# A change to a kernel

A Trainium2 kernel in Tile. Each change is traced through the code before it is run; then its result is given, and at the end why.

## The inputs

From the reference program:

~~~python
D_MODEL = 1024
BATCH = 1
SEQ = 512
DEPTH = 1
DEC_BATCH = 8
DEC_SEQ = 1
PAST_LEN = 4096
PAGE_SIZE = 128
N_RET_HEADS = 4
RET_DK = 256
RET_DV = 512
RET_QK = N_RET_HEADS * RET_DK
RET_V = N_RET_HEADS * RET_DV
CHUNK = 128
ROPE_BASE = 10000.0
CONV_CH = D_MODEL
CONV_WIDTH = 31
CONV_STATE = CONV_WIDTH - 1
D_FF = -(-(8 * D_MODEL) // (3 * 256)) * 256
EPS = 1e-6
SPLITS = [RET_QK, RET_QK, RET_V, RET_V, CONV_CH, CONV_CH, D_MODEL, D_MODEL]
D_IN = sum(SPLITS)
SPLIT_IDX = [int(v) for v in np.cumsum(SPLITS)[:-1]]
kernel_name = "retention_conformer_parallel_decoder_step"
_first_inputs = setup_inputs
_narrow_inputs = setup_inputs
~~~

The reference program's inputs, by name, type and shape:

~~~text
x_prompt: float32 [1, 512, 1024]
x_sample: float32 [8, 1, 1024]
c_prompt: float32 [1, 1024]
c_sample: float32 [8, 1024]
state_ret: float32 [1, 8, 4, 256, 512]
state_conv: float32 [1, 8, 30, 1024]
w_in: float32 [1, 1024, 10240]
w_ada: float32 [1, 1024, 6144]
b_ada: float32 [1, 6144]
g_pre1: float32 [1, 1024]
g_post1: float32 [1, 1024]
g_pre2: float32 [1, 1024]
g_post2: float32 [1, 1024]
conv_w: float32 [1, 31, 1024]
conv_b: float32 [1, 1024]
conv_ln_g: float32 [1, 1024]
conv_ln_b: float32 [1, 1024]
w_conv_out: float32 [1, 1024, 1024]
ret_gn_g: float32 [1, 2048]
w_ret_out: float32 [1, 2048, 1024]
w_out: float32 [1, 1024, 1024]
w_ffn_gate: float32 [1, 1024, 2816]
w_ffn_up: float32 [1, 1024, 2816]
w_ffn_down: float32 [1, 2816, 1024]
~~~

## The kernel

This version passes the check below. Parts that the changes do not touch are left out, as marked.

~~~python
from collections import deque
import numpy as np
import concourse.bass as bass
import concourse.tile as tile
from concourse import mybir
F32 = mybir.dt.float32
F32R = mybir.dt.float32r
I32 = mybir.dt.int32
AF = mybir.ActivationFunctionType
ALU = mybir.AluOpType
AX = mybir.AxisListType
PSUM = bass.MemoryType.PSUM
DRAM = bass.MemoryType.DRAM
P = 128
D = 1024
KT = 8
L = 512
NB = 8
T = L + NB
HT = T // 2
NH = 4
DK = 256
DV = 512
CW = 31
CS = CW - 1
DFF = 2816
NF = DFF // P
PAST = 4096
EPS = 1e-6
# ... lines 30 to 35 stand in the diff
V_CW = 120
V_GDEC = 368
V_COLS = 384
C_ONE = 128
C_SEL = 256
C_COLS = 265
def log_gamma():
    f = np.float32
    return np.log(f(1.0) - np.exp(np.linspace(np.log(f(1.0 / 32.0)), np.log(f(1.0 / 512.0)), NH, dtype=f)))
# ... lines 45 to 50 stand in the diff
    def __init__(self, k, src, shape, split=True):
        self.k, self.src, self.shape, self.want_split = k, src, list(shape), split
        self.raw = self.hi = self.lo = None
    def load(self):
        self.raw = self.k.t4(self.shape)
        self.k.nc.sync.dma_start(self.raw, self.src)
    def split(self):
        if self.want_split:
            self.hi, self.lo = self.k.split(self.raw, self.shape, late=self.k.late_w)
            self.raw = None
class Ctx:
    def __init__(self, tc, pools):
        self.tc, self.nc = tc, tc.nc
        self.big, self.mid, self.small, self.acc, self.ps, self.dram = pools
# ... lines 65 to 67 left out
        self.hq, self.lq = deque(), deque()
# ... lines 69 to 72 left out
    def t4(self, shape, dt=F32):
        return self._t(self.big, shape, dt, "T4")
    def t2(self, shape, dt=F32):
        return self._t(self.mid, shape, dt, "T2")
    def sm(self, shape, tag, dt=F32):
        return self._t(self.small, shape, dt, tag)
    def pacc(self):
        return self._t(self.acc, [P, 2, 512], F32, "acc")
    def pps(self):
        return self._t(self.ps, [P, 512], F32, "ps")
# ... lines 83 to 92 left out
    def add(self, out, a, b):
        self.tt(out, a, b, ALU.add)
    def sub(self, out, a, b):
        self.tt(out, a, b, ALU.subtract)
    def mul(self, out, a, b):
        self.tt(out, a, b, ALU.mult)
    def stt(self, out, a, s, b, op0, op1):
        self.dve(out, extra=40)
        self.nc.vector.scalar_tensor_tensor(out=out, in0=a, scalar=s, in1=b, op0=op0, op1=op1)
    def ts(self, out, a, s1, s2, op0, op1=None):
        self.dve(out, rate=1.92, extra=60)
        if op1 is None:
            self.nc.vector.tensor_scalar(out, a, s1, None, op0=op0)
        else:
            self.nc.vector.tensor_scalar(out, a, s1, s2, op0=op0, op1=op1)
    def act(self, out, a, func, bias=None, scale=None):
        kw = {}
        if bias is not None:
            kw["bias"] = bias
        if scale is not None:
            kw["scale"] = scale
        self.nc.scalar.activation(out, a, func, **kw)
    def copy(self, out, a):
        self.nc.scalar.copy(out, a)
    def split(self, raw, shape, tiles=None, late=None):
        if tiles is None:
            tiles = (self.t4(shape, F32R), self.t4(shape, F32R))
        hi, lo = tiles
        self.copy(hi, raw)
        if late is None:
            late = self.late
        late.append(lambda: self.sub(lo, raw, hi.bitcast(F32)))
        return hi, lo
# ... lines 126 to 128 left out
    def rsqrt(self, m, alloc):
        i1 = alloc(I32)
        self.ts(i1, m.bitcast(I32), 1, None, ALU.logical_shift_right)
        y = alloc(F32)
        self.ts(y.bitcast(I32), i1, -1.0, MAGIC, ALU.mult, ALU.add)
        a = alloc(F32)
        for _ in range(3):
            self.mul(a, y, y)
            self.stt(a, a, -0.5, m, ALU.mult, ALU.mult)
            self.stt(y, a, 1.5, y, ALU.add, ALU.mult)
        return y
    def rsqrt_tasks(self, q, ps_ap, n, out):
        b = {}
        def f0():
# ... lines 143 to 147 left out
            self.ts(y.bitcast(I32), i1, -1.0, MAGIC, ALU.mult, ALU.add)
            b["m"], b["y"], b["a"] = m, y, self.t2([P, n])
        def it(last):
            def f():
                m, y, a = b["m"], b["y"], b["a"]
                self.mul(a, y, y)
                self.stt(a, a, -0.5, m, ALU.mult, ALU.mult)
                self.stt(y, a, 1.5, y, ALU.add, ALU.mult)
                if last:
                    out["r"] = y
            return f
        self.task(q, 800, f0)
        for i in range(3):
            self.task(q, 1100, it(i == 2))
    def mm(self, out, w, x, start, stop):
        self.nc.tensor.matmul(out, lhsT=w, rhs=x, start=start, stop=stop)
    def task(self, q, cost, fn, tag=None):
        q.append((cost, fn, tag))
    def flush(self, q, tag):
        while any(t[2] == tag for t in q):
            q.popleft()[1]()
    def background(self):
        while True:
            q = self.hq if self.hq else self.lq
            if not q or self.dve_t + (0 if q is self.hq else q[0][0]) > self.pe_t:
# ... lines 173 to 175 left out
    def run(self, items, dma_ahead, split_ahead):
        pieces, first = [], {}
        for i, it in enumerate(items):
            for p in it.pieces:
                if p not in first:
                    first[p] = len(pieces)
                    pieces.append(p)
        loaded = done = 0
        tops = [max([first[p] for p in it.pieces], default=-1) + 1 for it in items]
# ... lines 185 to 191 stand in the diff
            fresh = done < tops[i]
            while done < min(len(pieces), want):
                pieces[done].split()
                done += 1
            if fresh:
                self.settle(self.late_w)
            if it.pre:
                it.pre()
                self.settle(self.late)
            it.pe()
            self.pe_t += it.cost
            self.background()
# ... lines 204 to 209 stand in the diff
            self.settle(self.late_w)
            self.settle(self.late)
def layer_body(tc, ins, outs):
    nc = tc.nc
    with tc.tile_pool(name="big", bufs=T4_BUFS) as big, tc.tile_pool(name="mid", bufs=T2_BUFS) as mid, \
            tc.tile_pool(name="small", bufs=1) as small, \
            tc.tile_pool(name="acc", bufs=2, space=PSUM) as acc, \
            tc.tile_pool(name="ps", bufs=4, space=PSUM) as ps, \
            tc.tile_pool(name="dram", bufs=1, space=DRAM) as dram, tc.manual_schedule():
        emit(Ctx(tc, (big, mid, small, acc, ps, dram)), ins, outs)
def halves(ap2d):
    return ap2d.rearrange("p (a b) -> p a b", a=2)
def emit(k, ins, outs):
    nc = k.nc
    mul, add, sub = k.mul, k.add, k.sub
    vec = k.sm([P, V_COLS], "vec")
    cst = k.sm([P, C_COLS], "cst")
    cT = k.sm([P, KT, 9], "cT")
    nc.scalar.dma_start(cT, ins["cT"])
    nc.gpsimd.dma_start(vec, ins["vec"])
    nc.gpsimd.dma_start(cst, ins["cst"])
    ident = cst[:, 0:P]
    ones = cst[:, C_ONE:C_ONE + P]
    sel = cst[:18, C_SEL:C_SEL + 9]
    mod = k.sm([P, 48, 9], "mod")
    X = []
    for p in range(4):
        x = k.t4([P, 2, T])
        nc.sync.dma_start(x, ins["xT"][:, 2 * p:2 * p + 2, :])
        X.append(x)
    cs32 = k.sm([P, KT, 9], "cs32")
    k.act(cs32, cT, AF.Silu)
    cs = k.sm([P, KT, 18], "cs", F32R)
    k.copy(cs[:, :, 0:9].bitcast(F32R), cs32)
    sub(cs[:, :, 9:18], cs32, cs[:, :, 0:9].bitcast(F32))
    def ada_src(blk, i):
        return ins["w_ada"][blk, i]
# ... lines 247 to 253 left out
        def post():
            o = blk * 4
            add(mod[:, o:o + 4, :], pe.t.rearrange("p (a b) -> p a b", b=16)[:, 0:4, 0:9],
                vec[:, V_BADA + o:V_BADA + o + 4].unsqueeze(2).to_broadcast([P, 4, 9]))
        return Item(pe, post, cost=1800)
    def ada_item(blk, native=False):
        pcs = [Piece(k, ada_src(blk, i), [P, 2, 512], split=not native) for i in range(4)]
        box = {}
        def post():
            e = k.t2([P, 512])
            n = 9 if native else 18
            k.copy(e[:n, :], box["ps"][:n, :])
            box["e"] = e
        def step(i):
            def pe():
                if i == 0:
                    box["ps"] = k.pps()
                t = box["ps"]
                pc = pcs[i]
                for c in range(2):
                    kt = 2 * i + c
                    if native:
                        k.mm(t[:9, :], cs32[:, kt, :], pc.raw[:, c, :], kt == 0, kt == KT - 1)
                    else:
                        k.mm(t[:18, :], cs[:, kt, :], pc.hi[:, c, :], kt == 0, False)
                        k.mm(t[:18, :], cs[:, kt, :], pc.lo[:, c, :], False, kt == KT - 1)
            return Item(pe, post if i == 3 else None, [pcs[i]], 1720 if native else 870)
        return [step(i) for i in range(4)] + [ada_finish(blk, lambda: box["e"], 9 if native else 18)]
    def fold(t, n, out=None):
        o = out if out is not None else k.t2([P, n])
        add(o, t[:, 0, :], t[:, 1, :])
        return o
    def rms_scale(ps_ap, n):
        m = k.t2([P, n])
        k.ts(m, ps_ap, 1.0 / D, EPS, ALU.mult, ALU.add)
        return k.rsqrt(m, lambda dt: k.t2([P, n], dt))
    box = {}
    def x_stats():
        sq = []
        for p in range(4):
            s = k.t4([P, 2, T])
            k.act(s, X[p], AF.Square)
# ... lines 296 to 299 left out
        box["sum"] = fold(sq[0], T)
    def col_sum_pe(src, dst, scale_cost=0):
        def pe():
            t = k.pacc()
            box[dst] = t
            for a in range(2):
                k.mm(t[:, a, :HT], ones, box[src][:, a * HT:(a + 1) * HT], True, True)
        return pe
    def x_stats_post():
# ... lines 309 to 345 stand in the diff
                    k.mm(t[:, a, :HT], wh, xh, kt == 0, False)
                    k.mm(t[:, a, :HT], wh, xl, False, False)
                for a in sides:
                    xh, _ = xin(S, kt, a)
                    k.mm(t[:, a, :HT], wl, xh, False, kt == n - 1)
        return pe
    def gemm(src, S, post, n=KT, sides=(0, 1), piece=None):
# ... lines 353 to 359 stand in the diff
        return t[:, :, :HT]
# ... lines 361 to 378 stand in the diff
            def f():
                mul(h2[i], h2[i], w[:, 15 * i:15 * i + 15].unsqueeze(3).to_broadcast([P, 15, KT, NB]))
            return f
        def rd(i):
            def f():
                k.dve(h2[i])
                nc.vector.tensor_reduce(out=scv if i == 0 else red, in_=h2[i].rearrange("p t k b -> p k b t"),
                                        op=ALU.add, axis=AX.X)
                if i == 1:
                    add(scv, scv, red)
                    add(scv, scv, vec[:, V_CB:V_CB + 8].unsqueeze(2).to_broadcast([P, KT, NB]))
            return f
# ... lines 391 to 397 stand in the diff
            return vec[:, c:c + 1]
        def first():
            conv[p] = k.t4([P, 2, T])
            c, g = conv[p], glu[p]
            for s in range(2):
                j = 2 * p + s
                k.ts(c[:, s, 0:L], g[:, s, 0:L], wcol(s, 0), vec[:, V_CB + j:V_CB + j + 1], ALU.mult, ALU.add)
                k.stt(c[:, s, L:T], g[:, s, L:T], wcol(s, 0), scv[:, j, :], ALU.mult, ALU.add)
        def tap(sh):
            def f():
                c, g = conv[p], glu[p]
                for s in range(2):
                    k.stt(c[:, s, sh:L], g[:, s, 0:L - sh], wcol(s, sh), c[:, s, sh:L], ALU.mult, ALU.add)
                if sh == CW - 1:
                    del glu[p]
            return f
# ... lines 414 to 440 stand in the diff
    retacc = {}
    hd = [dict() for _ in range(NH)]
    def head_kq(h):
        d = hd[h]
        res = []
        for nm, base in (("k", 8 + 2 * h), ("q", 2 * h)):
            def post0(t, nm=nm):
                raw = k.t4([P, 2, T])
                tb = k.t2([P, T])
                mul(halves(raw[:, 0, :]), pv(t), cos)
                mul(halves(tb), pv(t), sin)
                d[nm + "raw"], d[nm + "tb"] = raw, tb
            def post1(t, nm=nm):
                raw, tb = d[nm + "raw"], d[nm + "tb"]
                tcr = k.t2([P, T])
                mul(halves(tcr), pv(t), sin)
                mul(halves(raw[:, 1, :]), pv(t), cos)
                sub(raw[:, 0, :], raw[:, 0, :], tcr)
                add(raw[:, 1, :], raw[:, 1, :], tb)
                d[nm] = k.split(raw, [P, 2, T])
                if nm == "q":
                    pr = k.sm([P, 2, NB], "qkprod")
                    mul(pr, d["qraw"][:, :, L:T], d["kraw"][:, :, L:T])
                    qs = k.sm([P, NB], "qkp")
                    add(qs, pr[:, 0, :], pr[:, 1, :])
                    d["qkp"] = qs
            res.append(gemm(win(base), H, post0))
            res.append(gemm(win(base + 1), H, post1))
        return res
    def head_rows(h):
        d = hd[h]
        def pe():
            t, u = k.pps(), k.pps()
            d["rows_ps"], d["qk_ps"] = t, u
            for i, nm in enumerate(("qraw", "kraw")):
                for dt in range(2):
                    nc.tensor.transpose(t[:NB, i * DK + dt * P:i * DK + (dt + 1) * P], d[nm][:, dt, L:T], ident)
            k.mm(u[:, 0:NB], ones, d["qkp"], True, True)
        def post():
            r = k.t2([P, 512])
            k.copy(r[:NB, :], d["rows_ps"][:NB, :])
            nc.gpsimd.dma_start(qk_rows[h], r[:NB, :].rearrange("b (i d) -> b i d", i=2))
            q16 = k.sm([P, NB], "qk16")
            k.ts(q16, d["qk_ps"][:, 0:NB], 1.0 / 16.0, None, ALU.mult)
            d["qk16"] = q16
        return Item(pe, post, cost=900)
# ... lines 487 to 499 left out
            def f():
                if b + 2 < NB:
                    load(b + 2)
                for vt in range(4):
                    junk = k.t2([P, DK])
                    k.dve_t += 345
                    nc.vector.tensor_tensor_reduce(out=junk, in0=s0[b][:, vt, :], in1=d["qb", b // 4][:, b % 4, :],
                                                   op0=ALU.mult, op1=ALU.add, scale=1.0, scalar=0.0,
                                                   accum_out=d["y0"][:, vt, b:b + 1])
                del s0[b]
# ... lines 510 to 520 left out
    def sample_gn1(h):
# ... lines 522 to 533 left out
        def post():
            red = k.sm([P, NB], "sg_r")
            k.dve_t += 120
            nc.vector.tensor_reduce(out=red, in_=vb(d["sps"][:, 0:4 * NB].rearrange("p (v b) -> p v b", v=4)),
                                    op=ALU.add, axis=AX.X)
            k.stt(d["sy"], red.unsqueeze(1).to_broadcast([P, 4, NB]), -1.0 / DV, d["sy"], ALU.mult, ALU.add)
            sq = k.sm([P, 4, NB], "sg_t")
            mul(sq, d["sy"], d["sy"])
            d["ssq"] = sq
        return Item(pe, post, cost=430, pre=pre)
    def sample_gn2(h):
# ... lines 545 to 549 left out
        def post():
            red = k.sm([P, NB], "sg_r")
            k.dve_t += 120
            nc.vector.tensor_reduce(out=red, in_=vb(d["sps"][:, 0:4 * NB].rearrange("p (v b) -> p v b", v=4)),
                                    op=ALU.add, axis=AX.X)
            k.ts(red, red, 1.0 / DV, EPS, ALU.mult, ALU.add)
            cnt = [0]
            def al(dt):
                cnt[0] += 1
                return k.sm([P, NB], f"sg_n{cnt[0]}", dt)
            r = k.rsqrt(red, al)
            mul(d["sy"], d["sy"], r.unsqueeze(1).to_broadcast([P, 4, NB]))
            mul(d["sy"], d["sy"], vec[:, V_GN + 4 * h:V_GN + 4 * h + 4].unsqueeze(2).to_broadcast([P, 4, NB]))
        return Item(pe, post, cost=430)
    def head_v(h):
        d = hd[h]
        d["v"] = {}
        res = []
        for vt in range(4):
            def post(t, vt=vt):
                if vt % 2 == 0:
                    d["v"][vt // 2] = k.t4([P, 2, T])
                v = d["v"][vt // 2]
                k.copy(halves(v[:, vt % 2, :]), pv(t))
                k.copy(vsm[:, h, vt, :], v[:, vt % 2, L:T])
            res.append(gemm(win(16 + 4 * h + vt), H, post))
        return res
    def head_kt(h):
# ... lines 578 to 585 left out
        def post():
            hi, lo = k.t4([P, 4, DK], F32R), k.t4([P, 4, DK], F32R)
            for jt in range(4):
                src = d["kt_ps"][jt // 2][:, (jt % 2) * DK:(jt % 2 + 1) * DK]
                g = vec[:, V_GDEC + 4 * h + jt:V_GDEC + 4 * h + jt + 1]
                k.act(hi[:, jt, :], src, AF.Copy, scale=g)
                k.late.append(lambda jt=jt, src=src, g=g: k.stt(lo[:, jt, :], src, g, hi[:, jt, :].bitcast(F32),
                                                                ALU.mult, ALU.subtract))
            d["kd"] = (hi, lo)
        return Item(pe, post, cost=900)
    def head_scores(h):
        d = hd[h]
        d["P"] = {}
        res = []
# ... lines 600 to 602 left out
        for jt in range(4):
# ... lines 604 to 616 left out
            def post(jt=jt, o=o):
                n = L - jt * P
                if jt % 2 == 0:
                    d["P"][jt // 2] = (k.t4([P, 2, L], F32R), k.t4([P, 2, L], F32R))
                hi, lo = d["P"][jt // 2]
                r = k.t2([P, L])
                mul(r[:, :n], d["s_ps"][:, o:o + n], d["D"][:, :n])
                c = slice(jt * P, L)
                k.split(r[:, :n], None, (hi[:, jt % 2, c], lo[:, jt % 2, c]))
            res.append(Item(pe, post, cost=6 * (L - i0) * 0.42, pre=pre if jt == 0 else None))
        return res
    def head_vt(h):
        d = hd[h]
        d["V"] = {}
        res = []
        for jt in range(4):
# ... lines 633 to 638 left out
            def post(jt=jt):
                if jt % 2 == 0:
                    d["V"][jt // 2] = (k.t4([P, 2, DV], F32R), k.t4([P, 2, DV], F32R))
                hi, lo = d["V"][jt // 2]
                k.split(d["v_ps"], None, (hi[:, jt % 2, :], lo[:, jt % 2, :]))
            res.append(Item(pe, post, cost=440))
        return res
    def head_g(h):
        d = hd[h]
        d["g"] = {}
        res = []
        for vt in range(4):
            def post(t, vt=vt):
                if vt % 2 == 0:
                    d["g"][vt // 2] = k.t4([P, 2, T])
                k.act(halves(d["g"][vt // 2][:, vt % 2, :]), pv(t), AF.Silu)
            res.append(gemm(win(32 + 4 * h + vt), H, post))
        return res
    def head_y(h):
# ... lines 658 to 660 left out
        res = []
        mv = k.sm([P, 4, 2], "gn_mv")
        for it in range(4):
# ... lines 664 to 674 left out
            def post(it=it):
# ... lines 676 to 690 left out
                for i in range(4):
                    if i % 2 == 0:
                        d["y"][i // 2] = k.t4([P, 2, DV])
                    k.act(d["y"][i // 2][:, i % 2, :], d["y_ps"][i], AF.Identity, bias=nb[:, i:i + 1],
                          scale=r[:, i:i + 1])
# ... lines 696 to 711 left out
        def post():
            s = k.t4([P, 2, DV])
            k.copy(s, d["st_ps"])
            nc.gpsimd.dma_start(outs["ret_p"][h].rearrange("t p v -> p t v"), s)
        return Item(pe, post, cost=5200)
    def head_yt(h):
        d = hd[h]
        d["gated"] = []
        res = []
# ... lines 721 to 727 left out
            def post(vt=vt):
                g = d["g"][vt // 2]
                s = vt % 2
                gn = vec[:, V_GN + 4 * h + vt:V_GN + 4 * h + vt + 1]
                k.stt(g[:, s, 0:L], d["yt_ps"], gn, g[:, s, 0:L], ALU.mult, ALU.mult)
                mul(g[:, s, L:T], g[:, s, L:T], d["sy"][:, vt, :])
                if s == 1:
                    d["gated"].append(k.split(g, [P, 2, T]))
            res.append(Item(pe, post, cost=440))
        return res
    def head_out(h):
        d = hd[h]
        res = []
        for i in range(4):
            pc = Piece(k, ins["w_ret_out"][h, i], [P, 2, 4, P])
            for s in range(2):
                m = 2 * i + s
                holder = {}
                def pe(pc=pc, s=s, holder=holder):
                    gemm_pe(lambda kt: (pc.hi[:, s, kt, :], pc.lo[:, s, kt, :]), 4, d["gated"], holder)()
                def post(m=m, holder=holder):
                    if h == 0:
                        if m % 2 == 0:
                            retacc[m // 2] = k.t4([P, 2, T])
                        k.copy(halves(retacc[m // 2][:, m % 2, :]), pv(holder["t"]))
                    else:
                        r = halves(retacc[m // 2][:, m % 2, :])
                        add(r, pv(holder["t"]), r)
# ... lines 756 to 770 left out
        k.task(k.lq, 620, f3, tag=key)
    def ln_mean():
        def post():
# ... lines 774 to 776 left out
            for p in range(4):
                def f(p=p):
                    sub(conv[p], conv[p], m.unsqueeze(1).to_broadcast([P, 2, T]))
                    s = k.t4([P, 2, T])
                    k.act(s, conv[p], AF.Square)
                    sq[p] = s
# ... lines 783 to 787 left out
                if p:
                    k.task(k.lq, 1150, g)
            def fin():
                box["lnv"] = fold(sq[0], T)
            k.task(k.lq, 620, fin, tag="lnv")
        return Item(col_sum_pe("lns", "lm"), post, cost=870, pre=lambda: k.flush(k.lq, "lns"))
    CO = []
    def ln_var():
        def post():
            t = box["lv"]
            b = {}
            def f0():
                m = k.t2([P, T])
                k.ts(halves(m), pv(t), 1.0 / D, EPS, ALU.mult, ALU.add)
                b["r"] = k.rsqrt(m, lambda dt: k.t2([P, T], dt))
            f0()
            for p in range(4):
                def f(p=p):
                    c = conv[p]
                    mul(c, c, b["r"].unsqueeze(1).to_broadcast([P, 2, T]))
                    for s in range(2):
                        kt = 2 * p + s
                        k.act(c[:, s, :], c[:, s, :], AF.Silu, bias=vec[:, V_LNB + kt:V_LNB + kt + 1],
                              scale=vec[:, V_LNG + kt:V_LNG + kt + 1])
                def g(p=p):
                    CO.append(k.split(conv[p], [P, 2, T]))
                    del conv[p]
                k.task(k.lq, 1150, f)
                k.task(k.lq, 1150, g, tag="co" if p == 3 else None)
        return Item(col_sum_pe("lnv", "lv"), post, cost=870, pre=lambda: k.flush(k.lq, "lnv"))
    def interleave(*seqs):
        out = []
        for grp in zip(*seqs):
            for g in grp:
                out += g if isinstance(g, list) else [g]
        return out
    for h in range(NH):
# ... lines 825 to 841 stand in the diff
        box2 = {}
        def go():
            s0, kb = box2["s0"], box["kb", h, b // 4]
            kv = k.t4([P, 4, DK])
            for vt in range(4):
                k.act(kv[:, vt, :], kb[:, b % 4, :], AF.Copy, scale=vsm[:, h, vt, b:b + 1])
            def fin():
                k.stt(s0, s0, GAMMA[h], kv, ALU.mult, ALU.add)
                nc.gpsimd.dma_start(outs["ret_s"][h, b], s0)
            k.late.append(fin)
        def load():
            if b % 4 == 0:
                box["kb", h, b // 4] = bcast_rows(h, 1, b // 4)
            box2["s0"] = k.t4([P, 4, DK])
            nc.gpsimd.dma_start(box2["s0"], ins["sret"][h, b])
# ... lines 857 to 859 left out
    def with_states(seq, limit, step=1):
        out = []
        start = ns[0]
        def state_item(i):
# ... lines 864 to 871 left out
            return Item(pe)
        for n, it in enumerate(seq):
            out.append(it)
            if n % step == 0 and ns[0] < limit:
                out.append(state_item(ns[0]))
                ns[0] += 1
        return out
    sgr = {}
    def gr_item(j):
        def post(t):
            if j % 2 == 0:
                sgr[j // 2] = k.t4([P, 2, T])
            k.act(halves(sgr[j // 2][:, j % 2, :]), pv(t), AF.Sigmoid)
# ... lines 885 to 891 stand in the diff
    for j in range(KT):
        def post_c(t, j=j):
            g = k.t2([P, T])
            k.act(halves(g), pv(t), AF.Sigmoid)
            box["sgc"] = g
        def post_o(t, j=j):
            p, s = j // 2, j % 2
            mc = k.t2([P, T])
            mul(halves(mc), pv(t), halves(box["sgc"]))
            r = retacc[p][:, s, :]
            mul(r, r, sgr[p][:, s, :])
            add(r, r, mc)
            if s == 1:
                MG.append(k.split(retacc[p], [P, 2, T]))
                del retacc[p], sgr[p]
        merge.append(gemm(win(72 + j), H, post_c))
        it = gemm(ins["w_conv_out"][j], CO, post_o)
        if j == 0:
            it.pre = lambda: k.flush(k.lq, "co")
        merge.append(it)
    fill = deque(it for b in range(4, 10) for it in ada2[b])
    def filled(seq, n):
        out = []
        for it in seq:
            out.append(it)
            if it.pieces:
# ... lines 918 to 920 left out
        return out
    items += filled(seq, 1)
    items += with_states(filled(merge, 1), 12, 3)
    items += fill
    fill.clear()
    MX = {}
    XR = []
    run2 = {}
    GT = k.sm([P, KT, 9], "GT")
# ... lines 930 to 953 stand in the diff
            x = k.t4([P, 2, T])
            nc.gpsimd.dma_start(x, ins["xT"][:, 2 * p:2 * p + 2, :])
            XR.append(x)
    def sum_pe(key, a):
# ... lines 958 to 973 stand in the diff
            src = box["sp"]
# ... lines 975 to 990 stand in the diff
            src = box["sp"]
            b = {}
            def pair(p):
                def f():
                    t = k.t2([P, 2, HT])
                    mul(t, side(XR[p], a), b["r"].unsqueeze(1).to_broadcast([P, 2, HT]))
                    n = HT if a == 0 else L - HT
                    for s in range(2):
                        kt = 2 * p + s
                        k.act(t[:, s, :n], t[:, s, :n], AF.Identity, bias=mod[:, 24 + kt, 0:1],
                              scale=AM2[:, kt, 0:1])
                        if a == 1:
                            mul(t[:, s, n:], t[:, s, n:], AM2[:, kt, 1:9])
                            add(t[:, s, n:], t[:, s, n:], mod[:, 24 + kt, 1:9])
                    if a == 0:
                        H2.append((k.t4([P, 2, T], F32R), k.t4([P, 2, T], F32R)))
                    hi, lo = H2[p]
                    k.split(t, None, (side(hi, a), side(lo, a)))
                return f
            k.rsqrt_tasks(k.hq, src[:, :HT], HT, b)
            for p in range(4):
                k.task(k.hq, 1300, pair(p), tag=f"pre2_{a}" if p == 3 else None)
        return post
    def gains():
        mul(GT, mod[:, 16:24, :], vec[:, V_POST1:V_POST1 + 8].unsqueeze(2).to_broadcast([P, KT, 9]))
        scale_of(AM2, V_PRE2, 32)
# ... lines 1017 to 1023 stand in the diff
    for j in range(KT):
        items.append(wout(j, (0,)))
    wb = [wout(j, (1,)) for j in range(KT)]
    items += wb[:1]
    items.append(Item(sum_pe("mix", 0), post1(0), cost=220))
    items += wb[1:7]
    items.append(Item(sum_pe("x1", 0), pre2(0), cost=220, pre=hflush("post1_0")))
    items += wb[7:]
    items += ada2[10]
    items.append(Item(sum_pe("mix", 1), post1(1), cost=220))
    ACT = {}
    NLAG = 4
    def ffn(f, sides, pcs):
        def post_g(t):
            g = k.t2([P, T])
            if len(sides) == 2:
                k.act(halves(g), pv(t), AF.Silu)
            else:
                k.act(side(g, sides[0]), t[:, sides[0], :HT], AF.Silu)
            box["sg"] = g
        def post_u(t):
            p, s = f // 2, f % 2
            if p not in ACT:
                ACT[p] = (k.t4([P, 2, T], F32R), k.t4([P, 2, T], F32R))
            hi, lo = ACT[p]
            g = box["sg"]
            if len(sides) == 2:
                mul(halves(g), pv(t), halves(g))
                k.split(g, None, (hi[:, s, :], lo[:, s, :]))
            else:
                a = sides[0]
                mul(side(g, a), t[:, a, :HT], side(g, a))
                k.split(side(g, a), None, (side(hi[:, s, :], a), side(lo[:, s, :], a)))
        return [gemm(None, H2, post_g, sides=sides, piece=pcs[0]),
                gemm(None, H2, post_u, sides=sides, piece=pcs[1])]
    fpc = [(Piece(k, ins["w_gate"][f], [P, KT, P]), Piece(k, ins["w_up"][f], [P, KT, P])) for f in range(NF)]
    for f in range(NLAG):
# ... lines 1061 to 1065 left out
            items += ada2[11]
        if f == 1:
            items.append(Item(sum_pe("x1", 1), pre2(1), cost=220, pre=hflush("post1_1")))
    for f in range(NLAG):
        its = ffn(f, (1,), fpc[f])
        if f == 0:
            its[0].pre = hflush("pre2_1")
        items += its
    items += with_states([it for f in range(NLAG, NF) for it in ffn(f, (0, 1), fpc[f])], len(us))
# ... lines 1075 to 1081 stand in the diff
                if c == 0:
                    holder["t"] = k.pacc()
                t = holder["t"]
                for i in range(pc.shape[1]):
                    kt = 8 * c + i
                    for a in sides:
                        xh, xl = xin(ACT, kt, a)
                        k.mm(t[:, a, :HT], pc.hi[:, i, :], xh, kt == 0, False)
                        k.mm(t[:, a, :HT], pc.hi[:, i, :], xl, False, False)
                    for a in sides:
                        k.mm(t[:, a, :HT], pc.lo[:, i, :], xin(ACT, kt, a)[0], False, kt == NF - 1)
            res.append(Item(pe, (lambda: post(holder["t"])) if c == len(pcs) - 1 else None, [pc],
                            pc.shape[1] * 3 * 111 * len(sides)))
        return res
# ... lines 1096 to 1113 stand in the diff
    for m in range(KT - 2):
        items += down(m, (0, 1), dp[m])
    items += down(6, (0,), dp[6])
    items += down(7, (0,), dp[7])
    items += down(6, (1,), dp[6])
# ... lines 1119 to 1125 stand in the diff
             "w_out", "w_gate", "w_up", "w_down"]
_OUT_SHAPES = {
    "yT": (P, KT, T),
    "ret_p": (NH, 2, P, DV),
    "ret_s": (NH, NB, P, 4, DK),
    "conv_p": (P, KT, CS),
    "conv_s": (P, CS, KT, NB),
}
def _layouts(i):
    f = np.float32
    a = {n: np.asarray(v) for n, v in i.items()}
    xcat = np.concatenate([a["x_prompt"].reshape(L, D), a["x_sample"].reshape(NB, D)], 0)
    ccat = np.concatenate([a["c_prompt"].reshape(1, D), a["c_sample"].reshape(NB, D)], 0)
    def fm(m):
        return m.reshape(-1, KT, P).transpose(2, 1, 0)
# ... lines 1141 to 1147 left out
    gdec = np.stack([np.exp(lg[h] * (f(L - 1) - (jt * P + n))) for h in range(NH) for jt in range(4)], 1).astype(f)
    cw = a["conv_w"][0].T.reshape(KT, P, CW).transpose(1, 0, 2).reshape(P, KT * CW)
    vec = np.concatenate([col(a[nm][0]) for nm in ("g_pre1", "g_post1", "g_pre2", "g_post2", "conv_b", "conv_ln_g",
# ... lines 1151 to 1157 left out
    pos = np.concatenate([np.arange(L), np.full(NB, PAST)]).astype(f)
    ang = inv[:, None] * pos[None, :]
    rope = np.stack([np.cos(ang), np.sin(ang)], 1).astype(f)
    df = np.arange(L)[None, :] - np.arange(P)[:, None]
# ... lines 1162 to 1188 left out
def kernel(**inputs):
# ... lines 1190 to 1194 left out
    ins = {n: nc.dram_tensor(n, v.shape, mybir.dt.from_np(v.dtype), kind="ExternalInput").ap()
           for n, v in arrays.items()}
    outs = {n: nc.dram_tensor(n, s, F32, kind="ExternalOutput").ap() for n, s in _OUT_SHAPES.items()}
# ... lines 1198 to 1201 left out
~~~

## The check

Each version is built for the chip and then run in the instruction-level simulator with its race detector on. The run must end, and the outputs must be finite and agree with the reference within bounds. A version can fail by a data race, a semaphore race, a deadlock, NaN or inf, wrong values, a read of memory that it has not written, or a refusal by the build. The simulator fills memory that was never written with NaN and refuses most reads of bytes that still belong to an earlier tile. Tile gives a tile its slot at its first write; tiles of one tag take their slots in the order in which the code first writes them, while other ready work may be reordered; a deadlock over slots is found when the kernel is built.

## Change 1, to the kernel above

~~~diff
--- before.py
+++ after.py
@@ -30,6 +30,8 @@
 MAGIC = float(0x5F3759DF)
 T4_BUFS = 44
 T2_BUFS = 7
+DMA_AHEAD = 2
+SPLIT_AHEAD = 8000.0
 V_PRE1, V_POST1, V_PRE2, V_POST2, V_CB, V_LNG, V_LNB = (8 * i for i in range(7))
 V_GN = 56
 V_BADA = 72
@@ -45,6 +47,7 @@
 LOG_GAMMA = log_gamma()
 GAMMA = [float(np.exp(np.float32(v))) for v in LOG_GAMMA]
 class Item:
+    after = None
     def __init__(self, pe, post=None, pieces=(), cost=0.0, pre=None):
         self.pe, self.post, self.pieces, self.cost, self.pre = pe, post, list(pieces), cost, pre
 class Piece:
@@ -185,7 +188,13 @@
         top = 0
         for i, it in enumerate(items):
             top = max(top, tops[i])
-            want = max(top + split_ahead, max(tops[i:i + 2]))
+            want = max(top, max(tops[i:i + 2]))
+            t, j = 0.0, i + 1
+            while j < len(items) and t < split_ahead:
+                if tops[j]:
+                    want = max(want, min(tops[j], top + 3))
+                t += items[j].cost
+                j += 1
             while loaded < min(len(pieces), want + dma_ahead):
                 pieces[loaded].load()
                 loaded += 1
@@ -204,6 +213,8 @@
             if it.post:
                 self.dve_t = max(self.dve_t, self.pe_t)
                 it.post()
+            if it.after:
+                it.after()
             self.dve_t = max(self.dve_t, self.pe_t - 2000.0)
             if self.late and not self.late_w and self.lq:
                 self.lq.popleft()[1]()
@@ -309,37 +320,47 @@
         t = box["xs"]
         m = k.t2([P, T])
         k.ts(halves(m), t[:, :, :HT], 1.0 / D, EPS, ALU.mult, ALU.add)
-        r = k.rsqrt(m, lambda dt: k.t2([P, T], dt))
-        for p in range(4):
-            mul(X[p], X[p], r.unsqueeze(1).to_broadcast([P, 2, T]))
+        box["r"] = k.rsqrt(m, lambda dt: k.t2([P, T], dt))
     AM = k.sm([P, KT, 9], "AM")
     def scale_of(dst, gcol, mcol):
         g = vec[:, gcol:gcol + 8].unsqueeze(2).to_broadcast([P, KT, 9])
         k.stt(dst, mod[:, mcol:mcol + 8, :], 1.0, g, ALU.add, ALU.mult)
     H = []
-    def make_h():
+    def scale_x():
         scale_of(AM, V_PRE1, 8)
+        r = box["r"]
         for p in range(4):
+            xs = X[p][:, :, L:T]
+            mul(xs, xs, AM[:, 2 * p:2 * p + 2, 1:9])
             for s in range(2):
-                kt = 2 * p + s
-                xs = X[p][:, s, L:T]
-                mul(xs, xs, AM[:, kt, 1:9])
-                add(xs, xs, mod[:, kt, 1:9])
-                if s == 0:
-                    k.act(X[p][:, s, 0:L], X[p][:, s, 0:L], AF.Identity, bias=mod[:, kt, 0:1], scale=AM[:, kt, 0:1])
-                else:
-                    k.ts(X[p][:, s, 0:L], X[p][:, s, 0:L], AM[:, kt, 0:1], mod[:, kt, 0:1], ALU.mult, ALU.add)
-            H.append(k.split(X[p], [P, 2, T]))
-        X.clear()
+                k.stt(X[p][:, s, 0:L], X[p][:, s, 0:L], AM[:, 2 * p + s, 0:1], r[:, 0:L], ALU.mult, ALU.mult)
+            mul(xs, xs, r[:, L:T].unsqueeze(1).to_broadcast([P, 2, NB]))
+    def shift_x(ps):
+        def f():
+            for p in ps:
+                x = X[p]
+                hi, lo = k.t4([P, 2, T], F32R), k.t4([P, 2, T], F32R)
+                kt = 2 * p
+                add(x[:, :, L:T], x[:, :, L:T], mod[:, kt:kt + 2, 1:9])
+                for s in range(2):
+                    k.act(hi[:, s, 0:L], x[:, s, 0:L], AF.Identity, bias=mod[:, kt + s, 0:1])
+                k.copy(hi[:, :, L:T], x[:, :, L:T])
+                for s in range(2):
+                    k.stt(lo[:, s, 0:L], x[:, s, 0:L], mod[:, kt + s, 0:1], hi[:, s, 0:L].bitcast(F32), ALU.add,
+                          ALU.subtract)
+                sub(lo[:, :, L:T], x[:, :, L:T], hi[:, :, L:T].bitcast(F32))
+                H.append((hi, lo))
+        return f
     def xin(S, kt, a):
         hi, lo = S[kt // 2]
         c = slice(a * HT, (a + 1) * HT)
         return hi[:, kt % 2, c], lo[:, kt % 2, c]
-    def gemm_pe(wsrc, n, S, holder, sides=(0, 1)):
+    def gemm_pe(wsrc, n, S, holder, sides=(0, 1), lo=0, hi=None):
         def pe():
-            t = k.pacc()
-            holder["t"] = t
-            for kt in range(n):
+            if lo == 0:
+                holder["t"] = k.pacc()
+            t = holder["t"]
+            for kt in range(lo, n if hi is None else hi):
                 wh, wl = wsrc(kt)
                 for a in sides:
                     xh, xl = xin(S, kt, a)
@@ -353,7 +374,11 @@
         pc = piece or Piece(k, src, [P, n, P])
         holder = {}
         pe = gemm_pe(lambda kt: (pc.hi[:, kt, :], pc.lo[:, kt, :]), n, S, holder, sides)
-        return Item(pe, lambda: post(holder["t"]), [pc], n * 3 * 111 * len(sides))
+        it = Item(pe, lambda: post(holder["t"]), [pc], n * 3 * 111 * len(sides))
+        it.parts = lambda c: [Item(gemm_pe(lambda kt: (pc.hi[:, kt, :], pc.lo[:, kt, :]), n, S, holder, sides, a, b),
+                                   it.post if b == n else None, [pc], (b - a) * 3 * 111 * len(sides))
+                              for a, b in ((0, c), (c, n))]
+        return it
     def win(col):
         return ins["w_in"][col]
     def pv(t):
@@ -361,18 +386,17 @@
     items = []
     ada = {b: ada_item(b, native=True) for b in range(4)}
     ada2 = {b: ada_item(b, native=b >= 10) for b in range(4, 12)}
-    seq = ada[2][:4] + [Item(col_sum_pe("sum", "xs"), x_stats_post, cost=870)] + ada[3][:1] + ada[2][4:] + ada[3][1:4]
-    seq += ada[0][:1] + ada[3][4:] + ada[0][1:4] + ada[1][:1] + ada[0][4:] + ada[1][1:]
+    ada[3][4].after = scale_x
+    ada[0][4].after = shift_x((0, 1))
+    ada[1][4].after = shift_x((2, 3))
     x_stats()
-    items += seq
-    items.append(Item(make_h, None, cost=0))
     scv = k.sm([P, KT, NB], "scv")
     glu = {}
     conv = {}
     def conv_state():
         h2 = [k.t4([P, 15, KT, NB]) for _ in range(2)]
         for i in range(2):
-            nc.gpsimd.dma_start(h2[i], ins["sconv"][:, 15 * i:15 * i + 15])
+            nc.sync.dma_start(h2[i], ins["sconv"][:, 15 * i:15 * i + 15])
         w = vec[:, V_CW:V_CW + KT * CW].rearrange("p (k t) -> p t k", t=CW)
         red = k.sm([P, KT, NB], "cred")
         def go(i):
@@ -391,7 +415,7 @@
         for i in range(2):
             k.task(k.lq, 1100, go(i))
             k.task(k.lq, 1100, rd(i))
-        nc.gpsimd.dma_start(outs["conv_s"][:, 0:CS - 1], ins["sconv"][:, 1:CS])
+        nc.sync.dma_start(outs["conv_s"][:, 0:CS - 1], ins["sconv"][:, 1:CS])
     def conv_pair(p):
         def wcol(s, sh):
             c = V_CW + (2 * p + s) * CW + CS - sh
@@ -414,27 +438,33 @@
         k.task(k.lq, 1300, first)
         for sh in range(1, CW):
             k.task(k.lq, 1300, tap(sh), tag="conv" if sh == CW - 1 else None)
+    csn = k.t4([P, 2, T])
     for j in range(KT):
         def post_a(t, j=j):
             g = k.t2([P, T])
             k.act(halves(g), pv(t), AF.Sigmoid)
             box["sig"] = g
         def post_u(t, j=j):
+            if j == 5:
+                nc.sync.dma_start(csn, ins["rope"])
             if j % 2 == 0:
                 glu[j // 2] = k.t4([P, 2, T])
             g = glu[j // 2]
             mul(halves(g[:, j % 2, :]), pv(t), halves(box["sig"]))
-            if j == 0:
+            if j == 1:
                 conv_state()
             if j % 2:
                 conv_pair(j // 2)
                 p = j // 2
                 nc.gpsimd.dma_start(outs["conv_p"][:, 2 * p:2 * p + 2, :], g[:, :, L - CS:L])
                 nc.gpsimd.dma_start(outs["conv_s"][:, CS - 1, 2 * p:2 * p + 2, :], g[:, :, L:T])
-        items.append(gemm(win(56 + j), H, post_a))
-        items.append(gemm(win(48 + j), H, post_u))
-    csn = k.t4([P, 2, T])
-    nc.gpsimd.dma_start(csn, ins["rope"])
+        ga, gu = gemm(win(56 + j), H, post_a), gemm(win(48 + j), H, post_u)
+        if j == 0:
+            a, u = ga.parts(4), gu.parts(4)
+            items += ada[2][:4] + [Item(col_sum_pe("sum", "xs"), x_stats_post, cost=870)] + ada[3][:2] + ada[2][4:]
+            items += ada[3][2:4] + ada[0][:1] + ada[3][4:] + ada[0][1:] + [a[0], u[0]] + ada[1] + [a[1], u[1]]
+        else:
+            items += [ga, gu]
     cos, sin = halves(csn[:, 0, :]), halves(csn[:, 1, :])
     qk_rows = [k._t(k.dram, [NB, 2, DK], F32, f"rows{h}") for h in range(NH)]
     vsm = k.sm([P, NH, 4, NB], "vsm")
@@ -825,17 +855,17 @@
         kq, vs, gs = head_kq(h), head_v(h), head_g(h)
         y0a, y0b = sample_y0(h)
         if h == 0:
-            items += kq + vs[:1] + [head_rows(h), y0a] + vs[1:] + [y0b]
+            items += kq + vs[:1] + [head_rows(h), y0a] + vs[1:3] + [y0b] + vs[3:]
         else:
             yt, ro = head_yt(h - 1), head_out(h - 1)
-            items += [kq[0], sample_gn2(h - 1), kq[1], kq[2], yt[0], yt[1], kq[3], yt[2], yt[3], vs[0]]
+            items += [kq[0], sample_gn1(h - 1), kq[1], kq[2], sample_gn2(h - 1), kq[3], yt[0], yt[1], vs[0], yt[2],
+                      yt[3]]
             items += [head_rows(h), y0a, vs[1]] + ro[:2] + [vs[2]] + ro[2:4] + [y0b, vs[3]]
             items += ro[4:]
         sc, vt = head_scores(h), head_vt(h)
         if h == 2:
             items.append(Item(lambda: ln_sums("lns")))
         items += [head_kt(h), sc[0], sc[1], gs[0], sc[2], sc[3], gs[1], vt[0], vt[1], gs[2], vt[2], vt[3], gs[3]]
-        items.append(sample_gn1(h))
         items += head_y(h)
         items.append(head_state(h))
     def state_unit(h, b):
@@ -885,7 +915,7 @@
         return gemm(win(64 + j), H, post)
     gr = [gr_item(j) for j in range(KT)]
     yt, ro = head_yt(3), head_out(3)
-    seq = [gr[0], sample_gn2(3), gr[1], yt[0], yt[1], gr[2], yt[2], yt[3], gr[3], ln_mean(), gr[4], gr[5]]
+    seq = [gr[0], sample_gn1(3), gr[1], gr[2], sample_gn2(3), gr[3], yt[0], yt[1], gr[4], yt[2], yt[3], ln_mean(), gr[5]]
     seq += ro[:4] + [ln_var()] + ro[4:] + gr[6:]
     MG = []
     merge = []
@@ -930,24 +960,25 @@
     AM2 = k.sm([P, KT, 9], "AM2")
     def side(ap, a):
         return ap[..., a * HT:(a + 1) * HT]
-    def sum_sq(key, src, a):
-        s = k.t2([P, HT])
-        k.act(s, src, AF.Square)
-        if (key, a) in run2:
-            add(run2[key, a], run2[key, a], s)
-        else:
-            run2[key, a] = s
-    def proj_post(store, key, m, sides):
+    def sq_pair(key, src, a, p, s=None):
+        if s in (None, 0):
+            run2[key, a, p] = k.t2([P, 2, HT])
+        q = run2[key, a, p]
+        k.act(q if s is None else q[:, s, :], src, AF.Square)
+        if s in (None, 1) and 0 < p < 3:
+            add(run2[key, a, 0], run2[key, a, 0], run2.pop((key, a, p)))
+    def proj_post(store, key, m, sides, gain):
         def post(t):
             if m % 2 == 0 and m // 2 not in store:
                 store[m // 2] = k.t4([P, 2, T])
             dst = store[m // 2][:, m % 2, :]
-            if len(sides) == 2:
-                k.copy(halves(dst), pv(t))
-            else:
-                k.copy(side(dst, sides[0]), t[:, sides[0], :HT])
             for a in sides:
-                sum_sq(key, side(dst, a), a)
+                n = HT if a == 0 else L - HT
+                o, q = side(dst, a), t[:, a, :HT]
+                k.act(o[:, :n], q[:, :n], AF.Copy, scale=gain[:, m, 0:1])
+                sq_pair(key, q, a, m // 2, m % 2)
+                if a == 1:
+                    mul(o[:, n:], q[:, n:], gain[:, m, 1:9])
         return post
     def load_x():
         for p in range(4):
@@ -958,16 +989,11 @@
         def pe():
             t = k.pps()
             box["sp"] = t
-            k.mm(t[:, :HT], ones, run2.pop((key, a)), True, True)
+            for i, p in enumerate((0, 3)):
+                q = run2.pop((key, a, p))
+                for s in range(2):
+                    k.mm(t[:, :HT], ones, q[:, s, :], i + s == 0, i + s == 2)
         return pe
-    def apply_gain(dst, t, gain, res, kt, a):
-        if a == 0:
-            k.stt(dst, t, gain[:, kt, 0:1], res, ALU.mult, ALU.add)
-        else:
-            n = L - HT
-            k.stt(dst[:, :n], t[:, :n], gain[:, kt, 0:1], res[:, :n], ALU.mult, ALU.add)
-            mul(t[:, n:], t[:, n:], gain[:, kt, 1:9])
-            add(dst[:, n:], t[:, n:], res[:, n:])
     H2 = []
     def post1(a):
         def post():
@@ -975,16 +1001,14 @@
             b = {}
             def pair(p):
                 def f():
-                    t = side(MX[p], a)
+                    t, x = side(MX[p], a), side(XR[p], a)
                     mul(t, t, b["r"].unsqueeze(1).to_broadcast([P, 2, HT]))
-                    for s in range(2):
-                        apply_gain(side(XR[p][:, s, :], a), t[:, s, :], GT, side(XR[p][:, s, :], a), 2 * p + s, a)
-                    for s in range(2):
-                        sum_sq("x1", side(XR[p][:, s, :], a), a)
+                    add(x, x, t)
+                    sq_pair("x1", x, a, p)
                 return f
             k.rsqrt_tasks(k.hq, src[:, :HT], HT, b)
             for p in range(4):
-                k.task(k.hq, 2200, pair(p), tag=f"post1_{a}" if p == 3 else None)
+                k.task(k.hq, 2000, pair(p), tag=f"post1_{a}" if p == 3 else None)
         return post
     def pre2(a):
         def post():
@@ -1017,7 +1041,7 @@
     load_it = Item(load_x, gains)
     wpc = [Piece(k, ins["w_out"][j], [P, KT, P]) for j in range(KT)]
     def wout(j, sides):
-        return gemm(None, MG, proj_post(MX, "mix", j, sides), sides=sides, piece=wpc[j])
+        return gemm(None, MG, proj_post(MX, "mix", j, sides, GT), sides=sides, piece=wpc[j])
     def hflush(tag):
         return lambda: k.flush(k.hq, tag)
     items.append(load_it)
@@ -1075,7 +1099,7 @@
     Y = {}
     def down(m, sides, pcs):
         holder = {}
-        post = proj_post(Y, "y", m, sides)
+        post = proj_post(Y, "y", m, sides, GT2)
         res = []
         for c, pc in enumerate(pcs):
             def pe(c=c, pc=pc):
@@ -1096,18 +1120,17 @@
     def down_pieces(m):
         return [Piece(k, ins["w_down"][m][:, 8 * i:min(NF, 8 * i + 8), :], [P, min(8, NF - 8 * i), P])
                 for i in range(3)]
+    GT2 = k.sm([P, KT, 9], "GT2")
     def gains2():
-        mul(GT, mod[:, 40:48, :], vec[:, V_POST2:V_POST2 + 8].unsqueeze(2).to_broadcast([P, KT, 9]))
+        mul(GT2, mod[:, 40:48, :], vec[:, V_POST2:V_POST2 + 8].unsqueeze(2).to_broadcast([P, KT, 9]))
     def final(a):
         def post():
             r = rms_scale(box["sp"][:, :HT], HT)
             for p in range(4):
-                t = side(Y[p], a)
+                t, x = side(Y[p], a), side(XR[p], a)
                 mul(t, t, r.unsqueeze(1).to_broadcast([P, 2, HT]))
-                for s in range(2):
-                    x = side(XR[p][:, s, :], a)
-                    apply_gain(x, t[:, s, :], GT, x, 2 * p + s, a)
-                nc.sync.dma_start(outs["yT"][:, 2 * p:2 * p + 2, a * HT:(a + 1) * HT], side(XR[p], a))
+                add(x, x, t)
+                nc.sync.dma_start(outs["yT"][:, 2 * p:2 * p + 2, a * HT:(a + 1) * HT], x)
         return post
     dp = [down_pieces(m) for m in range(KT)]
     items.append(Item(gains2))
@@ -1119,7 +1142,7 @@
     items.append(Item(sum_pe("y", 0), final(0), cost=220))
     items += down(7, (1,), dp[7])
     items.append(Item(sum_pe("y", 1), final(1), cost=220))
-    k.run(items, 2, 2)
+    k.run(items, DMA_AHEAD, SPLIT_AHEAD)
     while k.lq:
         k.lq.popleft()[1]()
 _IN_ORDER = ["xT", "cT", "vec", "cst", "w_ada", "w_in", "rope", "decay", "sconv", "sret", "w_ret_out", "w_conv_out",
~~~

### Trace

1. The diff in order:
   - Constants `DMA_AHEAD`, `SPLIT_AHEAD`, and an `Item.after` hook.
   - `run`: `want` comes from a cost window, capped at `top + 3`.
   - `x_stats_post` stores `box["r"]`. `scale_x` and `shift_x` replace `make_h` and write AM, X, H (T4).
   - `gemm_pe` gains `lo`/`hi`, `gemm` gains `parts`, so acc tiles span items.
   - The first items are reordered. `sconv` and `rope` DMAs move to sync, `conv_state` moves to j == 1, and the `csn` write moves to j == 5.
   - `sample_gn1(h)` moves into the next head, and `y0b` for head 0 moves earlier.
   - `sum_sq` becomes `sq_pair` (T2 tiles [P, 2, HT]), `sum_pe` runs four matmuls, and gains are folded into `proj_post`.
   - New small tile GT2.

2. Is the modulation ready when `scale_x` runs? `scale_of(AM, V_PRE1, 8)` reads mod 8:16, and `o = blk * 4` makes those blocks 2 and 3. The list puts `ada[2][4:]` and then `ada[3][4:]` ahead of it, and `it.after()` follows `it.post()`. `box["r"]` was set by the col-sum item earlier. Ready.

3. `shift_x((0, 1))` hangs on `ada[0][4]` and reads mod 0:4, which is kt 0..3, all of block 0. `shift_x((2, 3))` hangs on `ada[1][4]` and reads mod 4:8, block 1. H is appended in order 0, 1, 2, 3. `a[0]`, `u[0]` run kt 0..3, needing H[0] and H[1]. `a[1]`, `u[1]` run kt 4..7 after block 1. Every gemm of j ≥ 1 comes later.

4. Values: prompt columns were (X·r)·AM + shift and are now (X·AM)·r, with the shift added inside hi and lo. hi = round(x + shift) by ACT; lo = (x + shift) − hi by `stt` with add, subtract. Sample columns: mul by AM (8 columns, 1:9), mul by r[:, L:T], add, copy, sub. All 520 columns of hi and lo are written (0:512 and 512:520), so no NaN column remains.

5. Split accumulation: `k.pacc()` is taken only at lo == 0. Start is at kt == 0, stop at kt == 7, and each side has its own 2 KiB bank. Could another group clear the bits while a and u stay open over `ada[1]`? acc has 2 tiles × 2 banks and ps has 4 banks, 8 in all. The ada matmuls use `k.pps()`. The finish item's pe is partly left out, but its `pe.t.rearrange("p (a b) -> ...")` needs a 2-D tile, which is the pps shape. So `first_mm`, which clears only its own bank (PSUM page of the Trainium skill), leaves a and u alone. Both acc slots are full during `ada[1]`, and the next `pacc` is in j = 1, after `a[1]`'s post has read a. No cycle.

6. `parts` closures: `a, b` pass as arguments; the inner lambda needs only pc. `it.post if b == n` gives post only to the second part. Both parts share `holder` and `pc`; the piece stays held over `ada[1]`, costing four extra T4 slots.

7. New lookahead: can an item run before its lo is written? `want` is at least `tops[i]`, a fresh piece triggers `settle(self.late_w)`, and each iteration ends with the same settle. For `a[1]`, tops is below `top` and its lo was settled long before. Closed.

8. T4 demand (44 slots). An ordinary gemm costs 8·3·111·2 = 5328; the window visits i+1 (t = 0) and i+2 (5328), then stops at 10656, so want = top + 2 as before. Late FFN: H2 8, ACT 22, XR 4 = 34, plus three split pieces 6 and two raw = 42. Single-sided items cost 2664, and four fit (7992 < 8000), so top + 3 is reachable. In the FFN first pass at f = 3 the following items reuse pieces, so want stays at top: 16 + H2 8 + XR 4 + ACT 4 + 2 raw = 34. At `wb[7]` the native ada pieces need one slot each and most w_out pieces are gone. The `ro` items of heads 0 to 2 stand among vs items (2664 + 5328), giving at most top + 2 there. The cap does not lift a printed peak.

9. X is no longer cleared. Does a Python reference hold the slots? H, CO, MG, XR, MX, H2 and ACT together come to 8+8+8+4+4+8+22 = 62 tiles with no deletion printed, against 44 slots. Release therefore appears to follow the last access, and X's is in `shift_x`.

10. T2 (7 slots, 2080 bytes; [P, 2, HT] is also 520 floats). `x_stats_post`: e, sum, m, i1, y, a = 6, then r and e. In the post1(0) phase: mix1_0, mix1_p, m, y, a, i1 = 6. During its pairs: mix two, r, x1_0, x1_p = 5. In pre2(0): mix two, m, y, a, i1 = 6; later r, two t, mix two and e = 6. Down: four y squares. final(0): y1_0, y1_3 and m, i1, y, a = 6, since the side-0 squares end at the matmuls that m's input depends on. Within seven.

11. `sq_pair` and `sum_pe` keys: p = 0 stays; p = 1, 2 are added and popped when s is 1 or None; p = 3 stays. `sum_pe` pops 0 and 3. The flags i + s are 0, 1, 1, 2: start once, stop once. Side 1 of mix is created at wb[0] under its own key. For y, m = 7 side 1 completes (y, 1, 3) before its sum.

12. Gains: norm statistics use ungained `q`, as before. GT is written by `gains` in `load_it`, before wout; GT2 by `gains2`, before down, after blocks 10 and 11. For side 1, n = 252, and columns 252:260 are written by `mul` with eight gains. r is multiplied later, and the product commutes. ACT and DVE both touch one PSUM bank, but Tile orders same-bank pairs. Copy with an AP scale already runs in `head_kt`.

13. `conv_state` at j == 1 precedes `conv_pair(0)` in the same post, so scv tasks stay ahead of `first` on lq. csn is written at j == 5, ahead of the head posts. The conv_s DMAs write disjoint rows (0:29 and 29).

14. `sample_gn1(h-1)` now precedes `head_rows(h)` and y0a of head h, which reuse single-buffer tags such as `qk16`, and precedes gn2 and yt, which read `sy`. Its pre and the y0 queueing are left out; s0 and qb slots might live longer there, and the printed lines cannot total that.

15. GT2 adds 288 bytes beside T4 183040 and T2 14560; the printed small tiles are around 8 KB, leaving room up to about 208 KiB.

16. Weighing: no printed line shows a fault. The riskiest new access is the accumulation of a and u held open over `ada[1]`, closed by `k.pps()` using other banks and by `if lo == 0`. The residual risk is slot deadlock near the moved sample items. The forecast is a pass.

Verdict before the run: it passes the check (chance of passing: 82 in 100).

### Result

The version passed the check.

## Why change 1 passed

A near version produced NaN or inf:

~~~text
output 0 (1, 512, 1024): relative error 1.858e-06 (under 2e-2 is asked for); farthest at (0, 275, 246): 10.207341194152832 for 10.207414627075195
output 1 (8, 1, 1024): relative error 2.126e-06 (under 2e-2 is asked for); farthest at (6, 0, 877): 7.4545135498046875 for 7.4544358253479
output 2 (1, 1, 4, 256, 512): relative error 7.021e-07 (under 2e-2 is asked for); farthest at (0, 0, 3, 255, 182): -101.24888610839844 for -101.25080871582031
output 3 (1, 8, 4, 256, 512): relative error 6.666e-07 (under 2e-2 is asked for); farthest at (0, 0, 1, 76, 203): 321.7969055175781 for 321.79736328125
[cut]
~~~

From that version to this one:

~~~diff
--- before.py
+++ after.py
@@ -446,4 +446,6 @@
             box["sig"] = g
         def post_u(t, j=j):
+            if j == 5:
+                nc.sync.dma_start(csn, ins["rope"])
             if j % 2 == 0:
                 glu[j // 2] = k.t4([P, 2, T])
@@ -454,6 +456,4 @@
             if j % 2:
                 conv_pair(j // 2)
-            if j == 5:
-                nc.sync.dma_start(csn, ins["rope"])
                 p = j // 2
                 nc.gpsimd.dma_start(outs["conv_p"][:, 2 * p:2 * p + 2, :], g[:, :, L - CS:L])
~~~

The easiest place to break was `post_u`, where the change starts the rope load. Here `if j == 5:` with `nc.sync.dma_start(csn, ins["rope"])` opens the function, so `p = j // 2` and both output DMAs stay under `if j % 2:`. They run at j = 1, 3, 5, 7, and p = 0 to 3 covers all eight channel tiles of `conv_p` and row 29 of `conv_s`. Rows 0 to 28 come from the separate copy in `conv_state`.

In the near version `if j == 5:` stands between `conv_pair(j // 2)` and `p = j // 2`. It captures those lines, so only p = 2 is stored. Pairs 0, 1 and 3 of `conv_p` and of the last `conv_s` row are never written, and the check fills unwritten memory with NaN. The rule comes from the code's block structure and the check's fill.

Outputs 0 to 3 in the message agree to about 2e-06 or better, which fits: later work reads `glu` in SBUF, not these DRAM outputs. The printed message is cut before the NaN output, so that it is a convolution state is likely rather than shown. The accumulation of `a` and `u` held open over `ada[1]` is also sound, because those items use `k.pps()` banks.

On a chip. No chip run of this version is shown, and a pass in the simulator leaves that open.

The trace in hindsight. The forecast was right. Steps 5, 6 and 12 close the computed path: four `ps` banks plus two `acc` tiles of two banks make eight, and the 252 + 8 columns of side 1 are all scaled. Step 13 reached `post_u` but, of its output DMAs, noted only that the conv_s rows are disjoint (0:29 and 29). It did not count which pairs are stored, the fault of the near version; the count is four of four.

Step 14 rested on left-out lines, as did part of step 5 for the finish item. Step 9 inferred slot release from 62 tiles against 44. The pass settles that the build finds no slot deadlock here and that the moved sample items give right values in the simulator.

To carry over. When a new `if` is put into a loop body that also stores outputs, check which following lines fall under it, and count the iterations that reach each output DMA against the full extent of the output tensor.
